# A change to a kernel

A Trainium2 kernel in raw Bass. Each change is traced through the code before it is run; then its result is given, and at the end why.

## The inputs

From the reference program:

~~~python
D_MODEL = 1024
BATCH = 1
SEQ = 256
DEPTH = 2
CTX_LEN = 256
GRID_W = 64
HEAD_DIM = 64
N_Q_HEADS = 8
N_KV_HEADS = 2
GQA_GROUP = N_Q_HEADS // N_KV_HEADS
Q_WIDTH = N_Q_HEADS * HEAD_DIM
KV_WIDTH = N_KV_HEADS * HEAD_DIM
CONV_WIDTH = D_MODEL - Q_WIDTH
CONV_KERNEL = 31
IN_COLS = Q_WIDTH + 2 * KV_WIDTH + 2 * CONV_WIDTH
Q_BLOCK = 128
ROPE_THETA = 10000.0
ATTN_SCALE = HEAD_DIM ** -0.5
PEER_HEADS = 8
PEER_KEYS = 128
PEER_N = PEER_KEYS * PEER_KEYS
PEER_QDIM = 128
PEER_HALF = PEER_QDIM // 2
PEER_TOPK = 16
PEER_CHUNK = 128
EPS = 1e-6
DEPTH_2 = 1
D_MIX = D_MODEL
D_ATTN = D_MIX // 2
N_Q_HEADS_2 = D_ATTN // HEAD_DIM
Q_PER_KV = N_Q_HEADS_2 // N_KV_HEADS
WINDOW = 128
BLOCK = WINDOW
D_SSM = D_MIX - D_ATTN
SSM_GROUP = 16
N_SSM_GROUPS = D_SSM // SSM_GROUP
STATE = 64
D_KV = N_KV_HEADS * HEAD_DIM
D_IN = D_ATTN + 2 * D_KV + D_SSM
D_FF = ((8 * D_MODEL // 3 + 127) // 128) * 128
N_MOD = 9
_drawn_inputs = setup_inputs
def setup_inputs(seed=0):
    out = dict(first_inputs(seed))
    for name, value in second_inputs(seed + 1).items():
        if name != "x":
            out[name + "_2"] = value
    return out
def setup_inputs(seed=0):
    import zlib
    import numpy as np
    out = dict(_drawn_inputs(seed))
    spreads = {}
    factors = {'q_gain': 8.0,
     'k_gain': 8.0,
     'conv_b': 3.409,
     'ln_g': 4.512,
     'ln_b': 4.835,
     'beta_attn': 4.75,
     'beta_conv': 4.914,
     'final_g': 2.85,
     'g_pre_ff1_2': 5.216,
     'g_post_ff1_2': 7.48,
     'g_pre_mix_2': 3.383,
     'g_post_mix_2': 12.21,
     'attn_sinks_2': 16.012,
     'ssm_a_re_2': 64.0,
     'ssm_a_im_2': 36.12,
     'ssm_log_step_2': 44.72,
     'ssm_b_re_2': 51.664,
     'ssm_b_im_2': 58.36,
     'ssm_c_re_2': 57.12,
     'ssm_c_im_2': 53.408,
     'ssm_b_glu_2': 39.808,
     'g_attn_out_2': 23.726,
     'g_ssm_out_2': 26.055,
     'g_pre_ff2_2': 5.677,
     'g_post_ff2_2': 26.998}
    for name, (base, spread) in spreads.items():
        noise = np.random.default_rng([zlib.crc32(name.encode()), seed]).standard_normal(out[name].shape)
        drawn = base * np.exp(spread * noise) if base else spread * noise
        out[name] = __import__('jax').numpy.asarray(drawn.astype(out[name].dtype))
    for name, factor in factors.items():
        out[name] = (out[name] * factor).astype(out[name].dtype)
    return out
~~~

## The kernel

This version passes the check below. Parts that the changes do not touch are left out, as marked.

~~~python
from contextlib import ExitStack
import numpy as np
import concourse.bass as bass
from concourse import mybir
F32 = mybir.dt.float32
F32R = mybir.dt.float32r
U32 = mybir.dt.uint32
ALU = mybir.AluOpType
ACT = mybir.ActivationFunctionType
AX = mybir.AxisListType
RING = 4
SLOT = 2048
AREA = 16300
EPS = 1e-6
FILL_A = (3, 3)
FILL_B = (5, 6)
FILL_C = (5, 6)
FILL_W = (2, 3)
TWO_PI = 6.283185307179586
VEC = {}
def _layout():
    n = 0
    for l in range(2):
        for name, w in (("b_mod", 48), ("q_gain", 1), ("k_gain", 1), ("conv_w", 124), ("conv_b", 4),
                        ("ln_g", 4), ("ln_b", 4), ("beta_attn", 4), ("beta_conv", 4)):
            VEC[f"{name}{l}"] = (n, w)
            n += w
    for name, w in (("c", 8), ("c_ctx", 8), ("c2", 8), ("final_g", 8), ("b_ada", 72), ("pre1", 8), ("post1", 8),
                    ("prem", 8), ("postm", 8), ("pre2", 8), ("post2", 8), ("ssm_d", 4), ("b_glu", 4), ("g_attn", 4),
                    ("g_ssm", 4), ("a_re", 16), ("a_im", 16), ("log_step", 16), ("sinks", 8)):
        VEC[name] = (n, w)
        n += w
    VEC["n"] = n
_layout()
CON = {}
def _con_layout():
    n = 0
    for name, w in (("ones", 128), ("blk", 128), ("ident", 128), ("rot", 128), ("cos", 256), ("sin", 256),
                    ("iota", 128), ("eps", 2), ("sel", 2)):
        CON[name] = (n, w)
        n += w
    CON["n"] = n
_con_layout()
class Program:
    def __init__(self, nc, ctx):
        self.nc, self.ctx = nc, ctx
        self.queue = {e: [] for e in ("pe", "act", "dve", "pool", "sp")}
        self.count = {e: 0 for e in self.queue}
        self.sem = {e: ctx.enter_context(nc.semaphore(f"done_{e}")) for e in self.queue}
        self.seen = {e: {} for e in self.queue}
        self.held = {}
    def new_sem(self, name):
        self.sem[name] = self.ctx.enter_context(self.nc.semaphore(name))
        self.count[name] = 0
        return name
    def wait(self, e, waits):
        todo = [waits]
        while todo:
            w = todo.pop()
            if w is None:
# ... lines 61 to 64 left out
            s, v = w
            if self.seen[e].get(s, 0) < v:
                self.seen[e][s] = v
                self.queue[e].append((s, v))
    def put(self, e, make, *waits):
        self.wait(e, list(waits) + [self.held.pop(e, None)])
        self.count[e] += 1
        self.queue[e].append((make, e, 1))
        return (e, self.count[e])
    def dma(self, e, sem, out, in_, *waits):
        self.wait(e, list(waits) + [self.held.pop(e, None)])
        self.count[sem] += 16
        self.queue[e].append((lambda eng: eng.dma_start(out, in_), sem, 16))
        return (sem, self.count[sem])
    def last(self, e):
        return (e, self.count[e])
    def phase(self, engines=("pe", "act", "dve")):
        now = [self.last(e) for e in engines]
        for e in list(engines) + ["pool"]:
            self.held[e] = [self.held.get(e), now]
    def emit(self, e, eng):
        for item in self.queue[e]:
            if len(item) == 2:
                eng.wait_ge(self.sem[item[0]], item[1])
            else:
                make, s, by = item
                make(eng).then_inc(self.sem[s], by)
def build(nc, A, out):
    with ExitStack() as ctx:
        _build(nc, ctx, A, out)
def _build(nc, ctx, A, out):
    pr = Program(nc, ctx)
    def sb(name, n):
        return ctx.enter_context(nc.sbuf_tensor(name, [128, n], F32))
    XT = sb("xT", 4096).rearrange("p (k t) -> p k t", k=8)
    fr = ctx.enter_context(nc.sbuf_tensor("fr", [128, 16384], F32R))
    HRs = [fr[:, 0:8192].rearrange("p (s k t) -> p s k t", s=2, k=8)]
    SR = [fr[:, 8192 + 2048 * i:8192 + 2048 * i + 2048].rearrange("p (s n) -> p s n", s=2) for i in range(2)]
    AG = [fr[:, 12288 + 2048 * i:12288 + 2048 * i + 2048].rearrange("p (s a t) -> p s a t", s=2, a=2) for i in range(2)]
    ACC = sb("acc", 4096).rearrange("p (k t) -> p k t", k=8)
# ... lines 105 to 109 left out
    ringt = sb("ring", RING * SLOT)
    area = sb("area", AREA)
    PS = [ctx.enter_context(nc.psum_tensor(f"ps{i}", [128, 512], F32)) for i in range(8)]
    scratch = nc.dram_tensor("w_scratch", (16, 128, 32, 128), F32, kind="Internal").ap()
    gscratch = nc.dram_tensor("g_scratch", (128, 128, 512), F32, kind="Internal").ap()
    def C(name):
        o, w = CON[name]
        return con[:, o:o + w]
    def V(name, j=None, w=1):
        o, n = VEC[name]
        return vec[:, o:o + n] if j is None else vec[:, o + j:o + j + w]
    MOD = [mods[:, 96 * l:96 * l + 96].rearrange("p (m s) -> p m s", s=2) for l in range(2)]
    ADA = mods[:, 192:264]
    bank_free = [None] * 8
    bank_next = [0]
    kept = set()
    def bank():
        while bank_next[0] % 8 in kept:
            bank_next[0] += 1
        b = bank_next[0] % 8
        bank_next[0] += 1
        return b
    pieces = []
    class Piece:
        def __init__(self, src, n):
            self.n = len(pieces)
            self.src, self.size = src, n
            self.release = None
            self.slot = self.n % RING
            self.ap = ringt[:, self.slot * SLOT:self.slot * SLOT + n]
            self.here = (slot_sem[self.slot], 16 * (self.n // RING + 1))
            pieces.append(self)
    slot_sem = [pr.new_sem(f"slot{i}") for i in range(RING)]
    def weight(w, c0, cols):
        k = w.shape[0] // 128
        src = w.rearrange("(k p) m -> p k m", p=128)[:, :, c0:c0 + cols]
        p = Piece(src, k * cols)
        p.w = p.ap.rearrange("p (k m) -> p k m", k=k)
        return p
    def mm(b, parts, *waits, first=True):
        def make(eng):
            for o, pairs in parts:
                for n, (lhs, rhs) in enumerate(pairs):
                    ins = eng.matmul(o, lhs, rhs, start=(n == 0), stop=(n == len(pairs) - 1))
            return ins
        return pr.put("pe", make, bank_free[b] if first else None, *waits)
    def tp(b, parts, *waits):
        def make(eng):
            for o, i in parts:
                ins = eng.transpose(o, i, C("ident"))
            return ins
        return pr.put("pe", make, bank_free[b], *waits)
    def act(o, i, f, *waits, **kw):
        return pr.put("act", lambda e: e.activation(o, i, f, **kw), *waits)
    def tt(o, a, b, op, *waits, e="dve"):
        return pr.put(e, lambda g: g.tensor_tensor(o, a, b, op), *waits)
    def ts(o, a, s1, s2, op0, op1, *waits, e="dve"):
        if op1 is None:
            return pr.put(e, lambda g: g.tensor_scalar(o, a, s1, None, op0), *waits)
        return pr.put(e, lambda g: g.tensor_scalar(o, a, s1, s2, op0, op1), *waits)
    def stt(o, a, s, b, op0, op1, *waits):
        return pr.put("dve", lambda g: g.scalar_tensor_tensor(out=o, in0=a, scalar=s, in1=b, op0=op0, op1=op1), *waits)
    def cp(o, i, *waits, e="dve"):
        if e == "act":
            return pr.put(e, lambda g: g.copy(o, i), *waits)
        return pr.put(e, lambda g: g.tensor_copy(o, i), *waits)
    M, AD, SU = ALU.mult, ALU.add, ALU.subtract
    def two_parts(hi, lo, x, *waits):
        t = cp(hi, x, *waits, e="act")
        return tt(lo, x, hi.bitcast(F32), SU, t, *waits)
    slot_free = [None] * 4
    slot_next = [0]
    def take_slot():
        i = slot_next[0] % len(SR)
        slot_next[0] += 1
        return i
    def split(x, shape, *waits):
        i = take_slot()
        t = two_parts(SR[i][:, 0, :], SR[i][:, 1, :], x, slot_free[i], *waits)
        v = [SR[i][:, s, :].rearrange("p (k m) -> p k m", k=shape) for s in range(2)]
        return i, v, t
    def three(lhs, rhs, terms):
        return [(lhs(a, k), rhs(b, k)) for k in terms for a, b in ((0, 0), (0, 1), (1, 0))]
    def project_all(w, order, T, t_in, take, lo=0, K=8):
        todo = []
        for c0 in order:
            cols = min(256, w.shape[1] - c0)
            todo.append((c0, cols))
        made = []
        def ahead():
            if todo:
                c0, cols = todo.pop(0)
                p = weight(w, c0, cols)
                for i in range(cols // 128):
                    made.append((c0 // 128 + i, p, i))
        pending = None
        while True:
            if not made:
                ahead()
            nxt = None
            if made:
                m, p, i = made.pop(0)
                x = p.w[:, :, 128 * i:128 * i + 128]
                sl = take_slot()
                hi = SR[sl][:, 0, :].rearrange("p (k m) -> p k m", k=8)
                lw = SR[sl][:, 1, :].rearrange("p (k m) -> p k m", k=8)
                t = two_parts(hi, lw, x, slot_free[sl], p.here)
                p.release = [t, pr.last("act")]
                nxt = (m, sl, (hi, lw), t)
            if pending is not None:
                m, sl, v, t = pending
                b = bank()
                t = mm(b, [(PS[b][:, 0:T - lo], three(lambda a, k: v[a][:, k, :], lambda c, k: HRs[0][:, c, k, lo:T],
                                                      range(8)))], t_in, t)
                slot_free[sl] = t
                take(m, b, t)
            if nxt is None:
                break
            pending = nxt
    class Lay:
        def __init__(self, base=0):
            self.at = base
        def take(self, n):
            v = area[:, self.at:self.at + n]
            self.at += n
            assert self.at <= AREA, self.at
            return v
# ... lines 237 to 239 left out
    t_x = pr.dma("act", s_x, XT, A["xT"].rearrange("(k p) t -> p k t", p=128))
    SC = scs[:, 0:256].rearrange("p (k s) -> p k s", s=32)
# ... lines 242 to 247 left out
    row_next = [0]
    def mod_vectors(w, c0, n, rhs, bias, dst, width, got):
        for j in range(n // 2):
            p = weight(w, 128 * c0 + 256 * j, 256)
            b = bank()
            def rows(eng, p=p, b=b):
                for i in range(2):
                    for q in range(4):
                        k = 2 * q + i
                        ins = eng.matmul(PS[b][32 * q:32 * q + 32, 0:256], rhs(k), p.w[:, k, :], start=(i == 0),
                                         stop=(i == 1))
                return ins
# ... lines 260 to 278 left out
        yield
    def mod_layer(l, c0, n, got):
        return mod_vectors(A["w_mod"][l], c0, n, lambda k: SC[:, k, :],
                           V(f"b_mod{l}", c0, n).unsqueeze(2).to_broadcast([128, n, 2]), MOD[l][:, c0:c0 + n, :], 2, got)
    def ada_layer(got):
        return mod_vectors(A["w_ada"], 0, 72, lambda k: SC2[:, k, :], V("b_ada"), ADA, 1, got)
    later = []
    def some(n):
        while n > 0 and later:
            if next(later[0], "end") == "end":
                later.pop(0)
                continue
            n -= 1
    def inverse_root(src, chunks, T, sq, rstd, n, eps_col, *waits, lhs="ones"):
        ts_sq = []
        for k in range(chunks):
            ts_sq.append(act(sq(k), src(k), ACT.Square, *waits))
        b = bank()
        t = mm(b, [(PS[b][:, 0:T], [(C(lhs), sq(k)) for k in range(chunks)])], ts_sq[-1], t_con)
        t = act(rstd, PS[b][:, 0:T], ACT.Sqrt, t, pr.last("dve"), scale=1.0 / n, bias=C("eps")[:, eps_col:eps_col + 1])
        bank_free[b] = t
        return pr.put("dve", lambda g: g.reciprocal(rstd, rstd), t)
    def add1(v):
        return ts(v, v, 1.0, None, AD, None, pr.last("dve"))
    def modulated(streams, T, mult_of, add_of, rstd, *waits, gain=None):
        t = inverse_root(lambda k: XT[:, k, 0:T], 8, T, lambda k: ACC[:, k, 0:T], rstd[:, 0:T], 1024, 0,
                         t_x, pr.last("dve"), pr.last("pe"))
# ... lines 306 to 314 left out
        for k in range(8):
            for s, (a, z) in streams:
                done[k] = ts(ACC[:, k, a:z], ACC[:, k, a:z], mult_of(k, s), add_of(k, s), M, AD, done[k], *waits)
        for k in range(8):
            t2 = two_parts(HRs[0][:, 0, k, 0:T], HRs[0][:, 1, k, 0:T], ACC[:, k, 0:T], done[k])
        return t2
    BOTH = [(0, (0, 256)), (1, (256, 512))]
    def attend(q, kT, vtok, dest, lay, tiles, q0, sinks, bias, t_in, side=lambda: None):
        W_ = 128 * max(len(k) for k in tiles)
# ... lines 324 to 332 left out
        def scores(n):
# ... lines 334 to 336 left out
            N = 128 * len(keys)
# ... lines 338 to 341 left out
            S = PS[b][:, 0:N]
            P = P3[n % 3][:, 0:N]
# ... lines 344 to 359 left out
        def turn(n):
# ... lines 361 to 363 left out
            PT = PT2[kv]
# ... lines 365 to 376 left out
        def values(i, kv):
            base = 64 * kv
            PT = PT2[kv]
# ... lines 380 to 398 left out
        LAG = 2
        for n in range(len(todo) + LAG + 1):
            if n < len(todo):
                scores(n)
            side()
            if 0 <= n - LAG < len(todo):
                turn(n - LAG)
            m = n - LAG - 1
            if m >= 0 and todo[m][2] == nq - 1:
                t = values(todo[m][0], todo[m][1])
        return t
    def merged(parts_of, T, beta, sq, rstd, t_ins):
        for half in range(2):
            t = inverse_root(lambda k: parts_of(half, k), 4, T, lambda k: sq[:, 4 * half + k, 0:T],
                             rstd[:, 0:T], 512, 0, t_ins[half], pr.last("pe"))
            ds = []
            for k in range(4):
                o = parts_of(half, k)
                ds.append(stt(o, o, beta(half, k), rstd[:, 0:T], M, M, t))
            for k in range(4):
                t = two_parts(HRs[0][:, 0, 4 * half + k, 0:T], HRs[0][:, 1, 4 * half + k, 0:T], parts_of(half, k), ds[k])
        return t
    def mixer(l):
        last = l == 1
        T = 512
        Tq = 256 if last else 512
        streams_q = BOTH[:1] if last else BOTH
        lay = Lay()
        q = lay.take(2048).rearrange("p (k t) -> p k t", k=4)
        kk = lay.take(512)
        vT = lay.take(512)
        vtok = lay.take(512).rearrange("p (c d) -> p c d", c=4)
        gp = lay.take(4 * 2 * 286).rearrange("p (c s t) -> p c s t", c=4, s=2)
        y = lay.take(2048).rearrange("p (k t) -> p k t", k=4)
        OT = lay.take(2048).rearrange("p (k t) -> p k t", k=4)
        rstd = lay.take(512)
        tmps = [lay.take(512) for _ in range(4)]
        t = modulated(BOTH, 512, lambda k, s: MOD[l][:, 8 + k, s:s + 1], lambda k, s: MOD[l][:, k, s:s + 1], rstd,
                      mod1[l])
        t_h = [t]
        W = A["w_in"][l]
        t_ms = pr.put("pool", lambda g: g.memset(gp, 0.0))
        got = {}
        def take_qk(m, b, t):
            o = q[:, m, 0:Tq] if m < 4 else kk[:, :] if m == 4 else vT[:, :]
            t = cp(o, PS[b][:, 0:Tq if m < 4 else 512], t, e="act")
            bank_free[b] = t
            got[m] = t
        project_all(W, [0, 256], Tq, t_h, take_qk)
        project_all(W, [512], 512, t_h, take_qk)
        t_q, t_v = got[3], got[5]
        b = bank()
        t = tp(b, [(PS[b][:, 128 * c:128 * c + 128], vT[:, 128 * c:128 * c + 128]) for c in range(4)], t_v)
        t_vt = cp(vtok, PS[b][:, :].rearrange("p (c d) -> p c d", c=4), t, e="act")
        bank_free[b] = t_vt
        sgs = {}
        def take_u(m, b, t):
            if m >= 10:
                sg = tmps[m % 2][:, 0:Tq]
                t = act(sg, PS[b][:, 0:Tq], ACT.Sigmoid, t, sgs.get(("free", m % 2)))
                sgs[m - 10] = (sg, t)
                bank_free[b] = t
            else:
                i = m - 6
                sg, t1 = sgs[i]
                for s, (a, z) in streams_q:
                    got["g"] = tt(gp[:, i, s, 15:271], PS[b][:, a:z], sg[:, a:z], M, t, t1, t_ms)
                sgs[("free", m % 2)] = got["g"]
                bank_free[b] = got["g"]
        project_all(W, [1280, 768, 1536, 1024], Tq, t_h, take_u)
        t_g = got["g"]
        for i in range(5):
            X = q[:, i, 0:Tq] if i < 4 else kk[:, :]
            TT = Tq if i < 4 else 512
            gain = V(f"q_gain{l}" if i < 4 else f"k_gain{l}")
            t1 = act(tmps[2][:, 0:TT], X, ACT.Square, pr.last("pe"))
            b = bank()
            t1 = mm(b, [(PS[b][:, 0:TT], [(C("blk"), tmps[2][:, 0:TT])])], t1)
            t1 = act(tmps[3][:, 0:TT], PS[b][:, 0:TT], ACT.Sqrt, t1, pr.last("dve"), scale=1.0 / 64, bias=C("eps")[:, 0:1])
            bank_free[b] = t1
            t1 = pr.put("dve", lambda g, TT=TT: g.reciprocal(tmps[3][:, 0:TT], tmps[3][:, 0:TT]), t1)
            t1 = stt(X, X, gain, tmps[3][:, 0:TT], M, M, t1)
            b = bank()
            t2 = mm(b, [(PS[b][:, 0:256], [(C("rot"), X[:, 0:256])])], t1)
            t3 = tt(tmps[0][:, 0:256], PS[b][:, 0:256], C("sin"), M, t2)
            bank_free[b] = t3
            t3 = tt(X[:, 0:256], X[:, 0:256], C("cos"), M, t2)
            t_qk = tt(X[:, 0:256], X[:, 0:256], tmps[0][:, 0:256], AD, t3)
        t_conv = {}
        def taps():
            for j in range(31):
                for i in range(4):
                    w = V(f"conv_w{l}", 31 * i + j)
                    for_s = gp[:, i, 0:len(streams_q), j:j + 256]
                    o = y[:, i, 0:Tq].rearrange("p (s t) -> p s t", t=256)
                    if j == 0:
                        t_conv[i] = ts(o, for_s, w, V(f"conv_b{l}", i), M, AD, t_g)
                    else:
                        t_conv[i] = stt(o, for_s, w, o, M, AD, t_conv[i])
                    yield
        tap = taps()
        def side(n=4 if not last else 8):
            for _ in range(n):
                next(tap, None)
            some(2)
        lay_a = Lay(lay.at)
        t_in = [t_qk, t_vt]
        t_o = attend(q, kk, vtok, lambda i: OT[:, i, 0:256], lay_a, [[0, 1, 2, 3]] * 2, 0, None, None, t_in, side)
        if not last:
            lay_a = Lay(lay.at)
            pr.phase(("pe", "act", "dve"))
            t_o = attend(q, kk, vtok, lambda i: OT[:, i, 256:512], lay_a, [[2, 3]] * 2, 256, None, None, t_in, side)
        for _ in tap:
            pass
        t_y = list(t_conv.values())
        b = bank()
        t = mm(b, [(PS[b][:, 0:Tq], [(C("ones"), y[:, k, 0:Tq]) for k in range(4)])], t_y)
        mu = tmps[0][:, 0:Tq]
        t = ts(mu, PS[b][:, 0:Tq], 1.0 / 512, None, M, None, t)
        bank_free[b] = t
        for k in range(4):
            t1 = tt(y[:, k, 0:Tq], y[:, k, 0:Tq], mu, SU, t)
        t = inverse_root(lambda k: y[:, k, 0:Tq], 4, Tq, lambda k: ACC[:, k, 0:Tq], rstd[:, 0:Tq], 512, 1, t1)
        for k in range(4):
            t1 = stt(y[:, k, 0:Tq], y[:, k, 0:Tq], V(f"ln_g{l}", k), rstd[:, 0:Tq], M, M, t)
            t_c = act(y[:, k, 0:Tq], y[:, k, 0:Tq], ACT.Silu, t1, bias=V(f"ln_b{l}", k))
        t = merged(lambda h, k: (OT if h == 0 else y)[:, k, 0:Tq], Tq,
                   lambda h, k: V(f"beta_attn{l}" if h == 0 else f"beta_conv{l}", k), ACC, rstd, [t_o, t_c])
        def take_o(m, b, t):
            for s, (a, z) in streams_q:
                t2 = stt(XT[:, m, a:z], PS[b][:, a:z], MOD[l][:, 16 + m, s:s + 1], XT[:, m, a:z], M, AD, t, mod2[l])
            bank_free[b] = t2
        project_all(A["w_o"][l], [0, 256, 512, 768], Tq, t, take_o)
        pr.phase()
    s_wst = [pr.new_sem(f"s_wst{i}") for i in range(2)]
# ... lines 534 to 537 left out
    def peer(l):
        T = 256 if l == 1 else 512
        if l == 1:
            HRs[0] = fr[:, 0:4096].rearrange("p (s k t) -> p s k t", s=2, k=8)
            for i in range(2):
                SR.append(fr[:, 4096 + 2048 * i:4096 + 2048 * i + 2048].rearrange("p (s n) -> p s n", s=2))
                slot_free[2 + i] = pr.last("pe")
        nt = T // 128
        streams = BOTH[:1] if l == 1 else BOTH
        lay = Lay()
        GS = [lay.take(512) for _ in range(2)]
# ... lines 549 to 552 left out
        SW = [lay.take(256) for _ in range(4)]
        TS_ = lay.take(256).rearrange("p (h r) -> p h r", r=16)
        TI = lay.take(256).bitcast(U32).rearrange("p (h r) -> p h r", r=16)
# ... lines 556 to 561 left out
        OH = lay.take(8 * 256).rearrange("p (h c q j) -> p h c q j", h=2, c=2, q=4)
        stage = [ACC[:, 4 * i:4 * i + 4, :].rearrange("p k t -> p (k t)") for i in range(2)]
        keys = lay.take(1024).rearrange("p (h k) -> p h k", h=8)
        t_h = modulated(streams, T, lambda k, s: MOD[l][:, 32 + k, s:s + 1], lambda k, s: MOD[l][:, 24 + k, s:s + 1],
                        rstd, mod2[l])
        got = {}
        def take_q(m, b, t):
            t = cp(qT[:, m, 0:T], PS[b][:, 0:T], t, e="act")
            bank_free[b] = t
            got["q"] = t
        some(100)
        project_all(A["peer_wq"][l], [0, 256, 512, 768], T, t_h, take_q)
        t_q = got["q"]
        pk = Piece(A["keysT"][l], 1024)
        t_keys = cp(keys, pk.ap.rearrange("p (h k) -> p h k", h=8), pk.here, e="act")
        pk.release = t_keys
        u_piece = {}
        u_made = {}
        def u_split(a):
            if a % 2 == 0:
                u_piece[a // 2] = Piece(A["peer_uT"][l, a // 2], 2048)
            p = u_piece[a // 2]
            u_made[a] = split(p.ap[:, 1024 * (a % 2):1024 * (a % 2) + 1024], 8, p.here)
            p.release = [u_made[a][2], pr.last("act")]
        def u_high(a):
            if a % 2 == 0:
                u_piece[a // 2] = Piece(A["peer_uT"][l, a // 2], 2048)
            p = u_piece[a // 2]
            i = take_slot()
            x = p.ap[:, 1024 * (a % 2):1024 * (a % 2) + 1024]
            u_made[a] = (i, x, cp(SR[i][:, 0, :], x, slot_free[i], p.here, e="act"))
        def u_low(a):
            i, x, t = u_made[a]
            p = u_piece[a // 2]
            t = tt(SR[i][:, 1, :], x, SR[i][:, 0, :].bitcast(F32), SU, t, p.here)
            p.release = [t, pr.last("act")]
            u_made[a] = (i, [SR[i][:, s, :].rearrange("p (k m) -> p k m", k=8) for s in range(2)], t)
        def u_product(a, steps):
            i, v, t = u_made.pop(a)
            b = bank()
            kept.add(b)
            pairs = three(lambda s, k: v[s][:, k, :], lambda s, k: HRs[0][:, s, k, 0:T], range(8))
            per = -(-len(pairs) // steps)
            for n in range(0, len(pairs), per):
                def make(eng, n=n):
                    for m in range(n, min(n + per, len(pairs))):
                        ins = eng.matmul(PS[b][:, 0:T], pairs[m][0], pairs[m][1], start=(m == 0),
                                         stop=(m == len(pairs) - 1))
                    return ins
                t = pr.put("pe", make, t, t_h, bank_free[b])
                yield None
            kept.discard(b)
            slot_free[i] = t
            yield (b, t)
        spilled = {}
        gs_free = [None, None]
        def spill(a, b, t):
            g = GS[a % 2][:, 0:T]
            t = act(g, PS[b][:, 0:T], ACT.Gelu, t, gs_free[a % 2])
            bank_free[b] = t
            spilled[a] = gs_free[a % 2] = pr.dma("pool", s_gst[a % 2], gscratch[a, :, 0:T], g, t)
        def early():
            u_split(0)
            a = 0
            while a in u_made:
                more = a < 125 and not ending
                for n, got_ in enumerate(u_product(a, 4)):
                    if got_ is None:
                        if n == 0 and more:
                            u_high(a + 1)
                        if n == 2 and more:
                            u_low(a + 1)
                        yield
                b, t = got_
                spill(a, b, t)
                a += 1
                yield
            while True:
                yield
        ending = []
        filling = early()
        def fill(n):
            for _ in range(n):
                next(filling)
        stage_free = [None, None]
        t_stored = []
# ... lines 648 to 652 left out
        def best16(sets):
            def each(f, waits):
                return [pr.put("dve", f(*x), w) for x, w in zip(sets, waits)]
            w0 = [x[4] for x in sets]
            t = each(lambda S, W, v, i, _: lambda g: g.max(v[:, 0:8], S), w0)
            t1 = each(lambda S, W, v, i, _: lambda g: g.match_replace(W, v[:, 0:8], S, -3.0e38), t)
            t = each(lambda S, W, v, i, _: lambda g: g.max_index(i[:, 0:8], v[:, 0:8], S), t)
            t2 = each(lambda S, W, v, i, _: lambda g: g.max(v[:, 8:16], W), t1)
            return each(lambda S, W, v, i, _: lambda g: g.max_index(i[:, 8:16], v[:, 8:16], W), t2)
        for tt_ in range(nt):
# ... lines 663 to 711 left out
            t = tp(b, [(PS[b][:, 128 * j:128 * j + 128], X) for j, X in enumerate((I1, I2, WW))], t5)
            t_i = cp(iT[:, :, 128 * tt_:128 * tt_ + 128], PS[b][:, 0:384].rearrange("p (c t) -> p c t", c=3), t)
            bank_free[b] = t_i
            fill(FILL_C[l])
            for tb in range(8):
                st = stage[n_st % 2]
                sv = st.rearrange("p (a t) -> p a t", t=16)
                for qd in range(4):
# ... lines 720 to 723 left out
                    for j in range(4):
                        t = ts(OH[:, half, 1, j, :], C("iota"), iT[:, 0, tok + j:tok + j + 1],
                               iT[:, 2, tok + j:tok + j + 1], ALU.is_equal, M)
                    b = bank()
                    t = mm(b, [(PS[b][:, 128 * j:128 * j + 128], [(OH[:, half, 0, j, :], OH[:, half, 1, j, :])])
                               for j in range(4)], t)
                    oh_free[half] = t
                    quad += 1
                    t = cp(sv[:, :, 4 * qd:4 * qd + 4], PS[b][:, :].rearrange("p (t a) -> p a t", t=4), t,
                           stage_free[n_st % 2], t_h, e="act")
                    bank_free[b] = t
                    fill(FILL_W[l])
                tbn = 8 * tt_ + tb
                t = pr.dma("pool", s_wst[n_st % 2], scratch[:, :, tbn, :].rearrange("g b x -> b g x"),
                           st.rearrange("p (g x) -> p g x", g=16), t, scratch_read[0])
                stage_free[n_st % 2] = t
                t_stored.append(t)
                n_st += 1
        ending.append(True)
        while u_made or kept:
            fill(1)
        if len(spilled) % 2:
            u_split(len(spilled))
            for got_ in u_product(len(spilled), 1):
                pass
            spill(len(spilled), *got_)
        na = len(spilled)
        pr.phase()
        now = [stage_free[0], stage_free[1]]
        lay = Lay(base)
        WG = [lay.take(4096) for _ in range(2)]
        GL = [lay.take(1024).rearrange("p (a t) -> p a t", a=2) for _ in range(2)]
        ntb = T // 16
        w_read = [now, now]
        a_free = [now, now]
        gl_free = [now, now]
        t_w, t_a, vp, t_gl = {}, {}, {}, {}
        yb = []
        if l == 1:
            yb = [bank() for _ in range(4)]
            kept.update(yb)
        t_acc = None
        def load_w(g8):
            if g8 < 16:
                t_w[g8] = pr.dma("pool", s_wrd[g8 % 2], WG[g8 % 2][:, 0:8 * T].rearrange("p (b x) -> p b x", x=128),
                                 scratch[g8, :, 0:ntb, :], w_read[g8 % 2], t_stored)
                scratch_read[0] = t_w[g8]
        def load_g(g):
            if 2 * g < na:
                n = min(2, na - 2 * g)
                t_gl[g] = pr.dma("pool", s_grd[g % 2], GL[g % 2][:, 0:n, 0:T],
                                 gscratch[2 * g:2 * g + n, :, 0:T].rearrange("a b t -> b a t"), gl_free[g % 2],
                                 [spilled[x] for x in range(2 * g, 2 * g + n)], pr.last("dve"))
        def weigh(a, b, t):
            g, j = a // 2, a % 2
            x = GL[g % 2][:, j, 0:T]
            if b is not None:
                t = act(x, PS[b][:, 0:T], ACT.Gelu, t, gl_free[g % 2])
                bank_free[b] = t
            wv = WG[(a // 8) % 2][:, 0:8 * T].rearrange("p (b a t) -> p a b t", a=8, t=16)[:, a % 8]
            t = tt(x.rearrange("p (b t) -> p b t", t=16), x.rearrange("p (b t) -> p b t", t=16), wv, M, t,
                   t_w[a // 8])
            w_read[(a // 8) % 2] = t
            t = two_parts(AG[g % 2][:, 0, j, 0:T], AG[g % 2][:, 1, j, 0:T], x, t, a_free[g % 2])
            t_a[a] = t
            gl_free[g % 2] = t
        units = []
        for g in range(65):
            if g < 64:
                for a in (2 * g, 2 * g + 1):
                    units.append(("u", a))
            if g >= 1:
                units += [("v", g - 1, 0), ("v", g - 1, 1)]
        def prepare(u):
            if u[0] == "u":
                if u[1] >= na and u[1] not in u_made:
                    u_split(u[1])
            else:
                g, mh = u[1], u[2]
                if mh == 0:
                    p = Piece(A["peer_v"][l].rearrange("(g a b) d -> g b a d", g=64, a=2)[g], 2048)
                    vp[g] = p
                p = vp[g]
                src = p.ap.rearrange("p (a d) -> p a d", a=2)[:, :, 512 * mh:512 * mh + 512]
                sl = take_slot()
                v = [SR[sl][:, s, :].rearrange("p (a d) -> p a d", a=2) for s in range(2)]
                t = two_parts(v[0], v[1], src, slot_free[sl], p.here)
                p.release = [t, pr.last("act")]
                vp[(g, mh)] = (sl, v, t)
        load_w(0)
        load_w(1)
        load_g(0)
        load_g(1)
        work = [u for u in units if u[0] == "v" or u[1] >= na]
        loaded = iter(u for u in units)
        prepare(work[0])
        n = 0
        for u in units:
            if u[0] == "u" and u[1] < na:
                weigh(u[1], None, t_gl[u[1] // 2])
            else:
                if n + 1 < len(work):
                    prepare(work[n + 1])
                n += 1
            if u[0] == "u":
                a = u[1]
                if a >= na:
                    for got_ in u_product(a, 1):
                        pass
                    weigh(a, *got_)
                if a % 8 == 7:
                    load_w(a // 8 + 2)
                if a % 2 == 1 and a >= 3:
                    load_g(a // 2 + 1)
            else:
                g, mh = u[1], u[2]
                sl, v, tv = vp[(g, mh)]
                for mi in range(4):
                    m = 4 * mh + mi
                    pairs = three(lambda s, a: v[s][:, a, 128 * mi:128 * mi + 128],
                                  lambda s, a: AG[g % 2][:, s, a, 0:T], range(2))
                    if l == 1:
                        o = PS[yb[m // 2]][:, 256 * (m % 2):256 * (m % 2) + 256]
                        def make(eng, o=o, pairs=pairs, g=g, m=m):
                            for n_, (x, y_) in enumerate(pairs):
                                ins = eng.matmul(o, x, y_, start=(g == 0 and n_ == 0 and m % 2 == 0),
                                                 stop=(g == 63 and n_ == 5 and m % 2 == 1), skip_group_check=True)
                            return ins
                        t = pr.put("pe", make, tv, t_a[2 * g + 1], bank_free[yb[m // 2]] if g == 0 else None)
                    else:
                        b = bank()
                        t = mm(b, [(PS[b][:, 0:T], pairs)], tv, t_a[2 * g + 1])
                        if g == 0:
                            t_acc = cp(ACC[:, m, 0:T], PS[b][:, 0:T], t, now)
                        else:
                            t_acc = tt(ACC[:, m, 0:T], ACC[:, m, 0:T], PS[b][:, 0:T], AD, t)
                        bank_free[b] = t_acc
                slot_free[sl] = t
                a_free[g % 2] = t
        for m in range(8):
            for s, (a, z) in streams:
                src = PS[yb[m // 2]][:, 256 * (m % 2):256 * (m % 2) + 256] if l == 1 else ACC[:, m, a:z]
                t2 = stt(XT[:, m, a:z], src, MOD[l][:, 40 + m, s:s + 1], XT[:, m, a:z], M, AD,
                         t if l == 1 else t_acc)
        for b in yb:
            kept.discard(b)
            bank_free[b] = t2
        pr.phase()
    mod1, mod2, ada_ready = [[], []], [[], []], []
    def plus_one(l, a, got):
        got.append(ts(MOD[l][:, a:a + 8, :], MOD[l][:, a:a + 8, :], 1.0, None, AD, None, got[-1]))
    def plus_one_later(l, a, got):
        plus_one(l, a, got)
        yield
    later.append(mod_layer(0, 0, 16, mod1[0]))
    some(100)
    plus_one(0, 8, mod1[0])
# ... lines 881 to 892 left out
    for j in (1, 4, 7):
        t_ada = ts(ADA[:, 8 * j:8 * j + 8], ADA[:, 8 * j:8 * j + 8], 1.0, None, AD, None, t_ada)
    pr.held["dve"] = [pr.held.get("dve"), t_ada]
    lay = Lay()
    rstd = lay.take(256)
    t = inverse_root(lambda k: XT[:, k, 0:256], 8, 256, lambda k: ACC[:, k, 0:256], rstd, 1024, 0, pr.last("dve"))
    for k in range(8):
        t = stt(XT[:, k, 0:256], XT[:, k, 0:256], V("final_g", k), rstd, M, M, t)
    sqb = area[:, AREA - 2048:AREA].rearrange("p (k t) -> p k t", k=8)
    def add_normed(src, gain, gate, factor, rstd, t_in):
        t = inverse_root(lambda k: src[:, k, 0:256], 8, 256, lambda k: sqb[:, k, :], rstd, 1024, 0, t_in,
                         pr.last("pe"))
        if factor != 1.0:
            t = ts(rstd, rstd, factor, None, M, None, t)
        for k in range(8):
            t1 = stt(src[:, k, 0:256], src[:, k, 0:256], V(gain, k), rstd, M, M, t)
            t2 = stt(XT[:, k, 0:256], src[:, k, 0:256], ADA[:, 8 * gate + k:8 * gate + k + 1], XT[:, k, 0:256],
                     M, AD, t1)
        pr.phase()
        return t2
    X1 = [(0, (0, 256))]
    def feed_forward(n, j0):
        lay = Lay()
        rstd = lay.take(256)
        F = lay.take(22 * 256).rearrange("p (m t) -> p m t", m=22)
        sg = [lay.take(256) for _ in range(2)]
        t_h = modulated(X1, 256, lambda k, s: ADA[:, 8 * (j0 + 1) + k:8 * (j0 + 1) + k + 1],
                        lambda k, s: ADA[:, 8 * j0 + k:8 * j0 + k + 1], rstd, gain=lambda k: V(f"pre{n}", k))
# ... lines 921 to 923 left out
        def finish(m, bg, tg, bu, tu):
            t1 = act(sg[m % 2], PS[bg][:, 0:256], ACT.Silu, tg, tf[0])
            bank_free[bg] = t1
            tf[0] = tt(F[:, m, :], sg[m % 2], PS[bu][:, 0:256], M, t1, tu)
            bank_free[bu] = tf[0]
        def take_gate(m, b, t):
            pend.append((m, b, t))
        def take_up(m, b, t):
            m_, bg, tg = pend.pop(0)
            assert m_ == m
            finish(m, bg, tg, b, t)
# ... lines 935 to 961 left out
        for m in range(8):
            b = bank()
            for kh in range(2):
# ... lines 965 to 967 left out
                p.w = p.ap.rearrange("p (k m) -> p k m", k=11)
                def make(eng, p=p, kh=kh, b=b):
                    for k in range(11):
                        ins = eng.matmul(PS[b][:, 0:256], p.w[:, k, :], F[:, 11 * kh + k, :],
                                         start=(kh == 0 and k == 0), stop=(kh == 1 and k == 10))
                    return ins
# ... lines 974 to 982 left out
    OT = lay.take(2048).rearrange("p (k t) -> p k t", k=8)
    base = lay.at
    q = lay.take(1024).rearrange("p (k t) -> p k t", k=4)
    kk = lay.take(256)
# ... lines 987 to 989 left out
    t_h = modulated(X1, 256, lambda k, s: ADA[:, 32 + k:33 + k], lambda k, s: ADA[:, 24 + k:25 + k], rstd,
                    gain=lambda k: V("prem", k))
    got2 = {}
    def take_p(m, b, t):
        o = q[:, m, :] if m < 4 else kk if m == 4 else vT if m == 5 else uT[:, m - 6, :]
        got2["p"] = cp(o, PS[b][:, 0:256], t, e="act")
        bank_free[b] = got2["p"]
# ... lines 997 to 1001 left out
    bank_free[b] = t_vt
    pb = Piece(A["alibi"], 2048)
    al = pb.ap.rearrange("p (h k) -> p h k", h=8)
    lay = Lay(base_a)
    pr.wait("dve", pb.here)
    t_o = attend(q, kk, vtok, lambda i: OT[:, i, :], lay, [[0], [0, 1]], 0,
                 lambda h: V("sinks", h), lambda h, qt, N: al[:, h, 256 - N:256], [t_p, t_vt])
    pb.release = pr.last("dve")
    pr.phase()
    lay = Lay(base)
    EC = lay.take(4096).rearrange("p (i t) -> p i t", i=16)
    ES = lay.take(4096).rearrange("p (i t) -> p i t", i=16)
# ... lines 1014 to 1019 left out
    BT = [lay.take(512).rearrange("p (c m) -> p c m", c=4) for _ in range(2)]
    CB = [lay.take(512).rearrange("p (i h) -> p i h", i=16) for _ in range(2)]
    keep = lay.at
    BB = [lay.take(512).rearrange("p (i h) -> p i h", i=16) for _ in range(2)]
# ... lines 1024 to 1026 left out
    D = lambda: pr.last("dve")
# ... lines 1028 to 1033 left out
    HI, MID, LO = 6.28125, 0.0019350051879882812, 3.019916e-07
# ... lines 1035 to 1064 left out
    for X in BB + CB:
        t = pr.put("dve", lambda e, X=X: e.memset(X, 0.0), t)
    def blocks(dst, src, t, scale=None):
        for s in range(2):
            t0 = ts(dst[64 * s:64 * s + 64, :, 16 * s:16 * s + 16], src[64 * s:64 * s + 64], scale or 1.0, None, M, None, t)
        return t0
# ... lines 1071 to 1080 left out
    pbc.release = t
    for s in range(2):
        b = bank()
        t1 = tp(b, [(PS[b][:, 128 * c:128 * c + 128], BB[s][:, 4 * c:4 * c + 4, :].rearrange("p i h -> p (i h)"))
                    for c in range(4)], t)
        t1 = cp(BT[s], PS[b][:, :].rearrange("p (c m) -> p c m", c=4), t1, e="act")
        bank_free[b] = t1
# ... lines 1088 to 1097 left out
        t1 = tt(a, s0, sN, M, t)
        t2 = tt(bb, s0, cN, M, t)
        t3 = tt(c1, c0, cN, M, t)
# ... lines 1101 to 1108 left out
    ZA = [lay2.take(512).rearrange("p (s t) -> p s t", s=2) for _ in range(2)]
    ZB = [lay2.take(512).rearrange("p (s t) -> p s t", s=2) for _ in range(2)]
    ZS = [T1[:, 512 * i:512 * i + 512].rearrange("p (s t) -> p s t", s=2) for i in range(2)]
    XS = [T2[:, 512 * i:512 * i + 512].rearrange("p (s t) -> p s t", s=2) for i in range(2)]
# ... lines 1113 to 1126 left out
        t1 = tt(a, bu, cB, M, t, D())
        for s in range(2):
            t2 = tt(bb_[:, s, :], bu[:, 1 - s, :], ES[:, i, :], M, t)
        bank_free[b] = t2
        tt(a[:, 0, :], a[:, 0, :], bb_[:, 0, :], AD, t2)
        t2 = tt(a[:, 1, :], a[:, 1, :], bb_[:, 1, :], SU, t2)
# ... lines 1133 to 1165 left out
    def take_w(m, b, t):
        got2["w"] = cp(ACC[:, m, 0:256], PS[b][:, 0:256], t, e="act")
        bank_free[b] = got2["w"]
    project_all(A["w_out"], [0, 256, 512, 768], 256, t, take_w)
    t2 = got2["w"]
# ... lines 1171 to 1181 left out
        got = pr.dma("sp", slot_sem[p.slot], dst, p.src, prev)
        assert got == p.here
    block = ctx.enter_context(nc.Block())
    @block.sync
    def _(eng):
        pr.emit("sp", eng)
    @block.tensor
    def _(eng):
        pr.emit("pe", eng)
    @block.scalar
    def _(eng):
        pr.emit("act", eng)
    @block.vector
    def _(eng):
        pr.emit("dve", eng)
    @block.gpsimd
    def _(eng):
        pr.emit("pool", eng)
def constants():
    con = np.zeros((128, CON["n"]), np.float32)
    def put(name, a):
        o, w = CON[name]
        con[:, o:o + w] = a
# ... lines 1205 to 1208 left out
    rot = np.zeros((128, 128), np.float32)
# ... lines 1210 to 1219 left out
    cos, sin = np.cos(ang).astype(np.float32), np.sin(ang).astype(np.float32)
# ... lines 1221 to 1233 left out
def kernel(**inputs):
    import concourse.bacc as bacc
    from concourse.bass_utils import run_bass_kernel_spmd
    I = {k: np.asarray(v) for k, v in inputs.items()}
    def cols(v):
        return v.reshape(-1, 128).T
    def heads(v):
        return v.reshape((2, 4, 64) + v.shape[1:]).swapaxes(0, 1).reshape(v.shape)
# ... lines 1242 to 1257 left out
    def in_cols(w):
        return np.concatenate([w[:, 0:512].reshape(-1, 2, 4, 64).swapaxes(1, 2).reshape(-1, 512), w[:, 512:]], 1)
    def out_rows(w):
        return np.concatenate([heads(w[0:512]), w[512:]], 0)
# ... lines 1262 to 1281 left out
    A = {k: nc.dram_tensor(f"in_{k}", v.shape, mybir.dt.from_np(v.dtype), kind="ExternalInput").ap()
         for k, v in arrays.items()}
    out = nc.dram_tensor("out_T", (1024, 256), F32, kind="ExternalOutput").ap()
# ... lines 1285 to 1288 left out
~~~

## The check

Each version is built for the chip and then run in the instruction-level simulator with its race detector on. The run must end, and the outputs must be finite and agree with the reference within bounds. A version can fail by a data race, a semaphore race, a deadlock, NaN or inf, wrong values, a read of memory that it has not written, or a refusal by the build. The simulator fills memory that was never written with NaN and refuses most reads of bytes that still belong to an earlier tile. The race detector takes semaphore waits and drains, with what follows from them, as order. Queue order serves between TensorE's matmuls and transposes, except in the row-tile case below; on another engine it does not order a compute instruction's write after an earlier compute instruction's read, whatever the distance. It also counts as data races, when nothing orders them, two engines on one PSUM bank and 32-partition quadrant, reads included; two matmuls from different row tiles of one tiling mode into one bank and quadrant; and two Pool instructions in which different Q7 cores both read or both write the same 16 partitions, the cores being counted from each operand's start partition. A wait on an engine's compute instruction covers its earlier compute instructions. Most reads of SBUF or PSUM bytes last written under another tensor's name are refused, padding included.

## Change 1, to the kernel above

~~~diff
--- before.py
+++ after.py
@@ -12,10 +12,10 @@
 SLOT = 2048
 AREA = 16300
 EPS = 1e-6
-FILL_A = (3, 3)
-FILL_B = (5, 6)
-FILL_C = (5, 6)
-FILL_W = (2, 3)
+FILL_A = (5, 5)
+FILL_B = (9, 9)
+FILL_C = (7, 7)
+FILL_W = (1, 1)
 TWO_PI = 6.283185307179586
 VEC = {}
 def _layout():
@@ -452,6 +452,35 @@
         t_vt = cp(vtok, PS[b][:, :].rearrange("p (c d) -> p c d", c=4), t, e="act")
         bank_free[b] = t_vt
         sgs = {}
+        def turned():
+            sizes = [Tq] * 4 + [512]
+            X = [q[:, i, 0:Tq] for i in range(4)] + [kk[:, :]]
+            gains = [V(f"q_gain{l}")] * 4 + [V(f"k_gain{l}")]
+            sq, rs, rot = y[:, 0:2, :], y[:, 2:4, :], OT[:, 0, 0:256]
+            t_sq, t_x, sq_free, rs_free = {}, {}, {}, {}
+            for n in range(7):
+                if n < 5:
+                    t_sq[n] = act(sq[:, n % 2, 0:sizes[n]], X[n], ACT.Square, [got.get(min(n, 3)), got[4]], sq_free.get(n - 2))
+                if 0 <= n - 1 < 5:
+                    i, TT = n - 1, sizes[n - 1]
+                    b = bank()
+                    t = mm(b, [(PS[b][:, 0:TT], [(C("blk"), sq[:, i % 2, 0:TT])])], t_sq[i])
+                    sq_free[i] = t
+                    r_ = rs[:, i % 2, 0:TT]
+                    t = act(r_, PS[b][:, 0:TT], ACT.Sqrt, t, rs_free.get(i - 2), scale=1.0 / 64, bias=C("eps")[:, 0:1])
+                    bank_free[b] = t
+                    t = pr.put("dve", lambda g, r_=r_: g.reciprocal(r_, r_), t)
+                    t_x[i] = rs_free[i] = stt(X[i], X[i], gains[i], r_, M, M, t)
+                if n >= 2:
+                    i = n - 2
+                    b = bank()
+                    t = mm(b, [(PS[b][:, 0:256], [(C("rot"), X[i][:, 0:256])])], t_x[i])
+                    t3 = tt(rot, PS[b][:, 0:256], C("sin"), M, t, got.get("qk"))
+                    bank_free[b] = t3
+                    t3 = tt(X[i][:, 0:256], X[i][:, 0:256], C("cos"), M, t)
+                    got["qk"] = tt(X[i][:, 0:256], X[i][:, 0:256], rot, AD, t3)
+                yield
+        turning = turned()
         def take_u(m, b, t):
             if m >= 10:
                 sg = tmps[m % 2][:, 0:Tq]
@@ -465,25 +494,13 @@
                     got["g"] = tt(gp[:, i, s, 15:271], PS[b][:, a:z], sg[:, a:z], M, t, t1, t_ms)
                 sgs[("free", m % 2)] = got["g"]
                 bank_free[b] = got["g"]
-        project_all(W, [1280, 768, 1536, 1024], Tq, t_h, take_u)
-        t_g = got["g"]
-        for i in range(5):
-            X = q[:, i, 0:Tq] if i < 4 else kk[:, :]
-            TT = Tq if i < 4 else 512
-            gain = V(f"q_gain{l}" if i < 4 else f"k_gain{l}")
-            t1 = act(tmps[2][:, 0:TT], X, ACT.Square, pr.last("pe"))
-            b = bank()
-            t1 = mm(b, [(PS[b][:, 0:TT], [(C("blk"), tmps[2][:, 0:TT])])], t1)
-            t1 = act(tmps[3][:, 0:TT], PS[b][:, 0:TT], ACT.Sqrt, t1, pr.last("dve"), scale=1.0 / 64, bias=C("eps")[:, 0:1])
-            bank_free[b] = t1
-            t1 = pr.put("dve", lambda g, TT=TT: g.reciprocal(tmps[3][:, 0:TT], tmps[3][:, 0:TT]), t1)
-            t1 = stt(X, X, gain, tmps[3][:, 0:TT], M, M, t1)
-            b = bank()
-            t2 = mm(b, [(PS[b][:, 0:256], [(C("rot"), X[:, 0:256])])], t1)
-            t3 = tt(tmps[0][:, 0:256], PS[b][:, 0:256], C("sin"), M, t2)
-            bank_free[b] = t3
-            t3 = tt(X[:, 0:256], X[:, 0:256], C("cos"), M, t2)
-            t_qk = tt(X[:, 0:256], X[:, 0:256], tmps[0][:, 0:256], AD, t3)
+        def take_u_and_turn(m, b, t):
+            take_u(m, b, t)
+            next(turning, None)
+        project_all(W, [1280, 768, 1536, 1024], Tq, t_h, take_u_and_turn)
+        for _ in turning:
+            pass
+        t_g, t_qk = got["g"], got["qk"]
         t_conv = {}
         def taps():
             for j in range(31):
@@ -492,7 +509,7 @@
                     for_s = gp[:, i, 0:len(streams_q), j:j + 256]
                     o = y[:, i, 0:Tq].rearrange("p (s t) -> p s t", t=256)
                     if j == 0:
-                        t_conv[i] = ts(o, for_s, w, V(f"conv_b{l}", i), M, AD, t_g)
+                        t_conv[i] = ts(o, for_s, w, V(f"conv_b{l}", i), M, AD, t_g, t_qk)
                     else:
                         t_conv[i] = stt(o, for_s, w, o, M, AD, t_conv[i])
                     yield
@@ -593,7 +610,7 @@
         def u_low(a):
             i, x, t = u_made[a]
             p = u_piece[a // 2]
-            t = tt(SR[i][:, 1, :], x, SR[i][:, 0, :].bitcast(F32), SU, t, p.here)
+            t = tt(SR[i][:, 1, :], x, SR[i][:, 0, :].bitcast(F32), SU, t, p.here, e="pool")
             p.release = [t, pr.last("act")]
             u_made[a] = (i, [SR[i][:, s, :].rearrange("p (k m) -> p k m", k=8) for s in range(2)], t)
         def u_product(a, steps):
@@ -763,6 +780,10 @@
             yb = [bank() for _ in range(4)]
             kept.update(yb)
         t_acc = None
+        acc_there = {}
+        held = max(na // 2 - 1, 0) if l == 0 else 0
+        while bank_next[0] % 8:
+            bank_next[0] += 1
         def load_w(g8):
             if g8 < 16:
                 t_w[g8] = pr.dma("pool", s_wrd[g8 % 2], WG[g8 % 2][:, 0:8 * T].rearrange("p (b x) -> p b x", x=128),
@@ -815,15 +836,16 @@
         load_g(0)
         load_g(1)
         work = [u for u in units if u[0] == "v" or u[1] >= na]
-        loaded = iter(u for u in units)
-        prepare(work[0])
+        ahead = 1 if l == 0 else 2
+        for u in work[:ahead]:
+            prepare(u)
         n = 0
         for u in units:
             if u[0] == "u" and u[1] < na:
                 weigh(u[1], None, t_gl[u[1] // 2])
             else:
-                if n + 1 < len(work):
-                    prepare(work[n + 1])
+                if n + ahead < len(work):
+                    prepare(work[n + ahead])
                 n += 1
             if u[0] == "u":
                 a = u[1]
@@ -850,13 +872,24 @@
                                                  stop=(g == 63 and n_ == 5 and m % 2 == 1), skip_group_check=True)
                             return ins
                         t = pr.put("pe", make, tv, t_a[2 * g + 1], bank_free[yb[m // 2]] if g == 0 else None)
+                    elif g < held:
+                        def make(eng, m=m, pairs=pairs, g=g):
+                            for n_, (x, y_) in enumerate(pairs):
+                                ins = eng.matmul(PS[m][:, 0:T], x, y_, start=(g == 0 and n_ == 0),
+                                                 stop=(g == held - 1 and n_ == 5), skip_group_check=True)
+                            return ins
+                        t = pr.put("pe", make, tv, t_a[2 * g + 1], bank_free[m] if g == 0 else None)
+                        if g == held - 1:
+                            bank_free[m] = t_acc = cp(ACC[:, m, 0:T], PS[m][:, 0:T], t, now,
+                                                      e="act" if m % 2 else "dve")
+                            acc_there[m] = t_acc
                     else:
                         b = bank()
                         t = mm(b, [(PS[b][:, 0:T], pairs)], tv, t_a[2 * g + 1])
                         if g == 0:
                             t_acc = cp(ACC[:, m, 0:T], PS[b][:, 0:T], t, now)
                         else:
-                            t_acc = tt(ACC[:, m, 0:T], ACC[:, m, 0:T], PS[b][:, 0:T], AD, t)
+                            t_acc = tt(ACC[:, m, 0:T], ACC[:, m, 0:T], PS[b][:, 0:T], AD, t, acc_there.get(m))
                         bank_free[b] = t_acc
                 slot_free[sl] = t
                 a_free[g % 2] = t
~~~

### Trace

1. The hunks, in order.
- FILL_A/B/C/W change how many steps of `early()` run at each `fill`; they touch PSUM banks, ring pieces, SR slots and GS.
- `turned()` is new in mixer: squares in `y[:,0:2]`, roots in `y[:,2:4]`, rotation in `OT[:,0,0:256]`, banks from `bank()`.
- `take_u_and_turn` replaces the five-trip loop. The first tap gains a wait on `t_qk`.
- `u_low` moves from DVE to Pool, and its ticket enters `u_made` and `p.release`.
- peer gains `acc_there`, `held` and an aligned `bank_next`.
- Prefetch depth is 2 for l=1.
- For l=0 the v groups below `held` accumulate in `PS[m]`, then are copied to ACC by ACT or DVE.

2. Fill counts. `more = a < 125`, so the last `a` is 125 and at most 126 products are spilled. An odd total is completed by the printed `if len(spilled) % 2`. `na` stays even and ≤126. The first fill calls are in left-out lines, so the exact total cannot be formed; the cap bounds it.

3. Are the inputs of `turned()` ready? Trip 0: Square writes `sq[0]` after `got[0], got[4]`, which are ACT copies of q0 and kk. Trip 1: Square of X1 into `sq[1]`; matmul 0; Sqrt into `rs[0]`; reciprocal waits Sqrt; stt waits reciprocal. Trip 2: Square into `sq[0]` waits `sq_free[0]`, the matmul; rotation of X0 waits `t_x[0]`. Trip 3: Sqrt for i=2 into `rs[0]` waits `rs_free[0]`, the stt. Trip 6: rotation of kk. Each in-place write of X follows Square through matmul and Sqrt, and the cos product waits for the rotation matmul `t`. Each write of `rot` waits the previous `got["qk"]`. These close.

4. `y` and `OT` afterwards: the first tap waits `t_qk`, the last DVE operation of trip 6, which is downstream of every square matmul and Sqrt. Attention receives `t_qk` through `t_in`. `got["g"]` and `got["qk"]` are separate keys. Removing `pr.last("pe")` loses nothing here, since each Square now waits its input copies through `got` and the earlier reader of its buffer through `sq_free`. Closed.

5. The `held` accumulation. With na=126, held=62. v(61) is issued in loop g=62, before u(126) in loop 63, and u(126) is the first call to `bank()`. So PS[0..7] are undisturbed while g=0..61 accumulate. `start` is set only at g=0, n_=0 of each bank, so the zero region holds one group. At g=0 each waits `bank_free[m]`. At g=61 the copies wait the last matmul and `now` (stage readers), and set `bank_free[m]`. At g=62 the DVE addition waits `acc_there.get(m)`, so odd m copied by ACT is ordered. The final XT update waits the last DVE `t_acc`. ACT reading PSUM and writing SBUF is legal. Closed.

6. Prefetch of 2 for l=1: SR has four slots. When work[n+2] is prepared, n and n+1 are live, and the new slot was that of n-2, whose `slot_free` is already set. Pieces are consumed in creation order with the release tickets placed in that order too. No cycle is seen.

7. `u_low` on Pool: both inputs and the output are SBUF, and all operands start at partition 0, so each Q7 core keeps its own partitions. The write of `SR[i][:,1,:]` waits the ACT copy, which waited `slot_free[i]`. The product waits the Pool ticket. SR itself is ordered.

8. The ring piece is the other shared memory. Who reads piece u0, and which tickets remain in its release? `early()` begins with `u_split(0)`: ACT copies high from the first half, then DVE subtracts, reading the same half: `tt(lo, x, hi.bitcast(F32), SU, t, *waits)`. It sets `p.release = [DVE ticket, last ACT]`. At n=0 of the product, `u_high(1)` makes an ACT copy from the second half. At n=2, `u_low(1)` puts a Pool subtraction on the same piece (1//2 = 0) and executes `p.release = [t, pr.last("act")]`. This replaces the list. Before the change `t` was a DVE ticket later than that of `u_split(0)`, so it covered it. Now `t` is a Pool ticket and no DVE ticket remains.

9. Does another chain carry the DVE read? Pool's `u_low(1)` waits the ACT copy `u_high(1)` and `p.here`. `u_high(1)` waits `slot_free` of the other SR slot, a TensorE product of the q projection put before `u_split(0)`, and `p.here`. ACT's high copy for a=0 precedes the DVE subtraction; it does not follow it. Product 0 on TensorE waits the DVE ticket, but neither `u_high(1)` nor `u_low(1)` waits on product 0. Pool's held tickets come from the end of mixer, also earlier.

10. Could later ACT work stand between? `pr.last("act")` is taken when `u_low(1)` is put. With FILL_A=5, the first `fill` performs steps n=0, 1, 2 in a row, so the last ACT instruction is `u_high(1)` itself. The place of the first fill is left out, but every constant that can come first (5, 9 or 7) is at least 3. FILL_W follows FILL_C in the printed order. So the release of u0 is {Pool u_low(1), ACT u_high(1)}.

11. Who overwrites the piece? RING=4, so u4 (a=8) takes the same slot. The tail prints `pr.dma("sp", slot_sem[p.slot], dst, p.src, prev)`; the line forming `prev` is left out, but `release` on each Piece is the only printed record of its readers. SP's earlier waits for u1..u3 concern the q-projection pieces and the keys piece, all older than `u_split(0)`. The refill is therefore not ordered after DVE's read of columns 0:1024. Actual timing probably puts the read first, but the detector takes only waits and drains, with what follows from them, as order.

12. Do later pieces share this? u1 has a=2 and a=3 both on Pool, so the a=3 ticket covers the earlier one. At an odd ending, `u_split(na-1)` replaces a Pool ticket by DVE and ACT ones. The ACT Gelu of the preceding spill waited the product that waited Pool, and the last ACT ticket covers it. That case closes. The fault is only at a=0/1, in both peer layers.

13. Weighing: mixer, `held` and prefetch come out ordered, and values are unaffected. The piece-0 release loses its only ticket for the DVE reader, on every schedule. The remaining doubt is the unseen `prev` line. The forecast is a data race between the DVE read in `u_split(0)` and the SP refill of that ring slot.

Verdict before the run: it fails with a data race (chance of passing: 19 in 100).

### Result

The version failed with a data race.

~~~text
RaceCondition: Single-core race (core 0)
READ(ring) without proper synchronization with prior op WRITE(ring) that updates slot0 to 432, but this READ only waited on slot0 >= 416. The prior op is SDMA packets on HWDGE queue of SP (qSPDynamicHW) engines 0,1,2,3,4,5,6,7,8,9,10,11,12,13,14,15 (#104 on engine 0).
Prior Instruction I-273 :  SP DMACopy wait:S[done_pool]>=2 out=[dt.float32@ring_set:[[8192, 128], [1, 2048]]] in=[dt.float32@in_peer_uT_set+1048576:[[2048, 128], [1, 2048]]] queue=qSPDynamicHW mode=Copy oob_is_err=True cce_op=AluOpType.bypass single_packet=False ant_dge_precooked=True  update:S[slot0]+=16
Current Instruction I-27275 : DVE TensorTensor wait:S[done_act]>=273 out=[dt.float32r@fr_set+9216:[[16384, 128], [1, 1024]]] in=[dt.float32@ring_set:[[8192, 128], [1, 1024]], dt.float32@fr_set+8192:[[16384, 128], [1, 1024]]] op=AluOpType.subtract  update:S[done_dve]++1
~~~

## Trying a fix

Steps 8 to 11 found this fault. I-273 is the refill with u4 (1048576 = 4 × 262144) and waits only for `done_pool` >= 2; I-27275 is the DVE subtraction of `u_split(0)`. `u_low` must extend the shared piece's release, not replace it.

~~~diff
--- before.py
+++ after.py
@@ -612,5 +612,5 @@
             p = u_piece[a // 2]
             t = tt(SR[i][:, 1, :], x, SR[i][:, 0, :].bitcast(F32), SU, t, p.here, e="pool")
-            p.release = [t, pr.last("act")]
+            p.release = [p.release, t, pr.last("act")]
             u_made[a] = (i, [SR[i][:, s, :].rearrange("p (k m) -> p k m", k=8) for s in range(2)], t)
         def u_product(a, steps):
~~~

The release of u0 now keeps the DVE ticket beside the Pool and ACT ones, so the refill with u4 waits for both readers in either layer. For other pieces it adds only an earlier Pool ticket or None. The list becomes nested, as `held` already is, and likely flattens alike in the left-out lines. The odd ending is covered through Gelu and the last ACT ticket. A race elsewhere in `turned()` or the `held` groups could still show, though both traced as ordered. Chance of passing: 88 in 100.

The patched version passed the check.

The patched version passed, so the kept DVE ticket cures the race and gives up no part of the change; it was not run on a chip. "waits only for `done_pool` >= 2" is false: the list that `u_low(1)` left also held an ACT ticket. "adds only an earlier Pool ticket or None" omits the earlier ACT ticket at odd a. The flattening was a guess at left-out lines; the pass bears it out. No hunk was tested alone.

## Why change 1 failed

The check gives the deciding rule: between a DVE read and an SP refill only semaphore waits and drains, with what follows from them, give order. Before the change both low-half subtractions ran on DVE, so the later ticket covered the earlier reader. A chip is exposed as well: the Trainium skill's architecture page says engines run in parallel and that unsynchronised access to shared memory is a real hazard. A late DVE read would take u4 data (not run).

The trace in hindsight. Steps 8 to 11 hold, but for the timing guess in step 11 (the message has the refill's write before the read), and decided it.

Step 11 rested on the left-out line that forms `prev`. The result settles that doubt: the detector found no order between the DVE read and the refill. Steps 2 and 10 left the place of the first fill open; a Pool count of 2 fits the mixer memset followed by `u_low(1)`. Step 12's claim that layer 1 shares the fault was not run separately; the message shows layer 0, and the patched version keeps the ticket in both layers. It leaves the list of `u_split` as it was, and its pass agrees with step 12 that the odd ending, if it occurs, is covered.

To carry over. When an instruction moves to another engine, check every place where its ticket replaces an earlier one: a single ticket covers the earlier reader only where both run on the same engine, or where waits order the ticket's instruction after that reader.
